# A change to a kernel

A Trainium2 kernel in Tile. Each change is traced through the code before it is run; then its result is given, and at the end why.

## The inputs

From the reference program:

~~~python
D_MODEL = 1024
BATCH = 1
SEQ = 1024
DEPTH = 2
DEC_BATCH = 8
DEC_SEQ = 1
PAST_LEN = 1024
PAGE_SIZE = 128
N_EVEN = (DEPTH + 1) // 2
N_ODD = DEPTH // 2
EPS = 1e-6
CONV_K = 4
ATT_HEADS = 8
ATT_HD = 64
ATT_W = ATT_HEADS * ATT_HD
ROT_DIM = ATT_HD // 4
ROPE_THETA = 500000.0
DILATION_PATTERNS = ((128, 1), (512, 4), (2048, 16))
WIN_MAX = max(w for w, _ in DILATION_PATTERNS)
SSD_HEADDIM = 64
SSD_INNER = D_MODEL
SSD_HEADS = SSD_INNER // SSD_HEADDIM
SSD_GROUPS = 2
SSD_STATE = 128
SSD_CHUNK = 128
SSD_CONV_CH = SSD_INNER + 2 * SSD_GROUPS * SSD_STATE
EVEN_SPLITS = (ATT_W, ATT_W, ATT_W, ATT_W, SSD_INNER, SSD_CONV_CH, SSD_HEADS)
EVEN_IN = sum(EVEN_SPLITS)
EVEN_MIX = ATT_W + SSD_INNER
MLSTM_INNER = 2 * D_MODEL
MLSTM_HEADS = 8
MLSTM_HD = MLSTM_INNER // MLSTM_HEADS
MLSTM_CHUNK = 128
ODD_SPLITS = (MLSTM_INNER, MLSTM_INNER, MLSTM_INNER, MLSTM_INNER, MLSTM_HEADS, MLSTM_HEADS, MLSTM_INNER)
ODD_IN = sum(ODD_SPLITS)
~~~

The reference program's inputs, by name, type and shape:

~~~text
x_prompt: float32 [1, 1024, 1024]
x_sample: float32 [8, 1, 1024]
cache_attn_k: float32 [1, 8, 1024, 8, 64]
cache_attn_v: float32 [1, 8, 1024, 8, 64]
state_ssd_conv: float32 [1, 8, 3, 1536]
state_ssd: float32 [1, 8, 16, 64, 128]
state_mlstm_conv: float32 [1, 8, 3, 4096]
state_mlstm_c: float32 [1, 8, 8, 256, 256]
state_mlstm_n: float32 [1, 8, 8, 256]
state_mlstm_m: float32 [1, 8, 8]
norm_w: float32 [2, 1024]
final_norm_w: float32 [1024]
w_in_even: float32 [1, 1024, 4624]
w_out_even: float32 [1, 1536, 1024]
ssd_conv_w: float32 [1, 4, 1536]
ssd_conv_b: float32 [1, 1536]
ssd_dt_bias: float32 [1, 16]
ssd_a_log: float32 [1, 16]
ssd_d: float32 [1, 16]
ssd_norm_w: float32 [1, 1024]
w_in_odd: float32 [1, 1024, 10256]
w_out_odd: float32 [1, 2048, 1024]
mlstm_conv_w: float32 [1, 4, 4096]
mlstm_conv_b: float32 [1, 4096]
mlstm_igate_b: float32 [1, 8]
mlstm_fgate_b: float32 [1, 8]
mlstm_norm_w: float32 [1, 2048]
~~~

## The kernel

This version passes the check below. Parts that the changes do not touch are left out, as marked.

~~~python
from collections import deque
from contextlib import ExitStack
import concourse.bass as bass
from concourse import mybir
F32 = mybir.dt.float32
F32R = mybir.dt.float32r
AF = mybir.ActivationFunctionType
ALU = mybir.AluOpType
AX = mybir.AxisListType
PSUM = bass.MemoryType.PSUM
DRAM = bass.MemoryType.DRAM
T = 1032
NP = 1024
NS = 8
CH = 344
W1 = 388
VC = 258
KB = 3
SLABS0 = 15
SLABS1 = 15
PS_MM = 3
EPS = 1e-6
PIECES = ((0, 128), (128, 128), (256, 256), (512, 520))
LOG1P = [1.0, 1.0 / 3, 1.0 / 5, 1.0 / 7, 1.0 / 9, 1.0 / 11, 1.0 / 13, 1.0 / 15]
def body(ctx, tc, I, O):
    nc = tc.nc
    V, A, G, PE = nc.vector, nc.scalar, nc.gpsimd, nc.tensor
    mult, add, sub, mx, mn = ALU.mult, ALU.add, ALU.subtract, ALU.max, ALU.min
    load = nc.sync.dma_start
    store = nc.sync.dma_start
    def pool(name, bufs=1, stack=ctx, **kw):
        return stack.enter_context(tc.tile_pool(name=name, bufs=bufs, **kw))
    gcst = pool("gcst")
    smg = pool("smg", 2)
    xpool = pool("xpool", 16)
    rawp = pool("rawp", 3)
    tmpp = pool("tmpp", 4)
    ps = pool("ps", 4, space=PSUM)
    dr = pool("dr", 1, space=DRAM)
    cur = {}
    def scope(tag, slabs):
        st = ctx.enter_context(ExitStack())
        cur["stack"] = st
        cur["cst"] = pool("cst" + tag, 1, st)
        cur["sm"] = pool("sm" + tag, 2, st)
        cur["slab"] = pool("slab" + tag, slabs, st)
        return st
    def S(name, dt=F32):
        return cur["slab"].tile([128, 1040], dt, tag="S", name=name)
    def XS(name, dt=F32R):
        return xpool.tile([128, 1040], dt, tag="X", name=name)
    def EP(name, dt=F32):
        return cur["ep"].tile([128, 1040], dt, tag="E", name=name)
    def SM(name, shape, bufs=2, dt=F32):
        return cur["sm"].tile(shape, dt, tag=name, name=name, bufs=bufs)
    def R(name, shape, bufs=2):
        return SM(name, shape, bufs, F32R)
    def MM(name="mm"):
        return ps.tile([128, 512], F32, tag="mm", name=name, bufs=PS_MM)
    def X(name="ax"):
        return ps.tile([128, 512], F32, tag="ax", name=name, bufs=8 - PS_MM)
    def TMP(name="tmp"):
        return tmpp.tile([128, 520], F32, tag="tmp", name=name)
    def D(name, shape):
        return dr.tile(shape, F32, name=name)
    def C(name, shape, src=None, p=None):
        t = (p or cur["cst"]).tile(shape, F32, name=name)
        if src is not None:
            load(t, src)
        return t
    def split(hi, lo, src, eng=V):
        A.copy(hi, src)
        eng.tensor_tensor(lo, src, hi.bitcast(F32), sub)
    def wsplit(src, n, th, tl, eng=V):
        raw = rawp.tile([128, 1040], F32, tag="raw", name="raw")
        load(raw[:, :n], src)
        split(th[:, :n], tl[:, :n], raw[:, :n], eng)
        return th, tl
    def mm3(out, terms):
        n = 3 * len(terms)
        i = 0
        for ah, al, bh, bl in terms:
            for l, r in ((ah, bh), (ah, bl), (al, bh)):
                PE.matmul(out, l, r, start=i == 0, stop=i == n - 1)
                i += 1
    class Weights:
        def __init__(self, srcs, engs=(V,), first=()):
            self.engs = deque(engs)
            self.first = deque(first)
            self.srcs = deque(srcs)
            self.ready = deque()
        def fetch(self):
            if self.srcs:
                src, n = self.srcs.popleft()
                p = cur["w"]
                th = p.tile([128, 1024], F32R, tag="wh", name="wh")
                tl = p.tile([128, 1024], F32R, tag="wl", name="wl")
                eng = self.first.popleft() if self.first else self.engs[0]
                self.ready.append(wsplit(src, n, th, tl, eng))
                self.engs.rotate(-1)
        def next(self, ahead=1):
            while len(self.ready) <= ahead and self.srcs:
                self.fetch()
            return self.ready.popleft()
    def proj_c(w, xh, xl, c):
        p = MM("pf")
        cs = slice(c * CH, (c + 1) * CH)
        terms = []
        for k in range(8):
            ws = slice(k * 128, (k + 1) * 128)
            terms.append((w[0][:, ws], w[1][:, ws], xh[k][:, cs], xl[k][:, cs]))
        mm3(p[:, :CH], terms)
        return p
    layer0 = scope("0", SLABS0)
    xs0 = []
    def x_load(c0, n):
        kk = 1024 // min(n, 512)
        tiles = [S(f"x{c0}").rearrange("p (j t) -> p j t", j=kk)[:, :, :n] if n == 520 else S(f"x{c0}")[:, : kk * n].rearrange("p (j t) -> p j t", j=kk) for _ in range(8 // kk)]
        for j, t in enumerate(tiles):
            load(t, I["xT"][:, j * kk : j * kk + kk, c0 : c0 + n])
        xs0.append(lambda k: tiles[k // kk][:, k % kk])
    x_load(*PIECES[0])
    ident = C("ident", [128, 128], I["ident"], gcst)
    normw = C("normw", [128, 2, 8], I["normw"], gcst)
    ones = C("ones", [128, 128], None, gcst)
    G.memset(ones, 1.0)
    mhalf = C("mhalf", [128, 16], None, gcst)
    G.memset(mhalf, -0.5)
    def blocks(n):
        w = 65 if n == 260 else 128
        return w, [(o, min(w, n - o)) for o in range(0, n, w)]
    def stat_r(accs, n, scale, post):
        p = X("pst")
        r = smg.tile([128, 8], F32, tag="str", name="str")
        w, bl = blocks(n)
        for j, (o, m) in enumerate(bl):
            for i, acc in enumerate(accs):
                PE.matmul(p[:m, j : j + 1], acc[:, o : o + m], ones[:, 0:1], start=i == 0, stop=i == len(accs) - 1)
        nb = n // w
        for m, js in ((w, slice(0, nb)), (n % w, slice(nb, nb + 1))):
            if m:
                rs = r[:m, js]
                V.tensor_scalar(rs, p[:m, js], scale, EPS, mult, add)
                G.tensor_tensor(rs, rs, mhalf[:m, js], ALU.pow)
                if post != 1.0:
                    V.tensor_scalar(rs, rs, post, None, mult)
        return r
    def r_bcast(r, n):
        out = []
        for j, (o, m) in enumerate(blocks(n)[1]):
            if o % 512 == 0:
                p = X("prb")
                out.append((o, min(512, n - o), p))
            dg = smg.tile([128, 128], F32, tag="dg", name="dg")
            V.tensor_scalar(dg[:m, :m], ident[:m, :m], r[:m, j : j + 1], None, mult)
            PE.matmul(p[:, o % 512 : o % 512 + m], ones[:m, :], dg[:m, :m], start=True, stop=True)
        return out
    def hsum(acc, src, first, dve=False):
        q = acc if first else TMP("sq")[:, : src.shape[-1]]
        if dve:
            V.tensor_tensor(q, src, src, mult)
        else:
            A.activation(q, src, AF.Square)
        if not first:
            V.tensor_tensor(acc, acc, q, add)
    def scaled(t, src, wcol, pbs):
        for o, w, p in pbs:
            V.scalar_tensor_tensor(t[:, o : o + w], src[:, o : o + w], wcol, p[:, :w], mult, mult)
    def sink(src, wcol, pbs, hi, lo, eng=V, xs=None):
        scaled(src, src, wcol, pbs)
        split(hi, lo, src, eng)
        if xs is not None:
            split(xs[:, 0:8], xs[:, 8:16], src[:, 512:520])
    def pairs(tiles):
        return lambda k, c0, w: tiles[k // 2][:, (k % 2) * 520 + c0 : (k % 2) * 520 + c0 + w]
    def gate_c(w, xh, xl, c, dst):
        p = proj_c(w, xh, xl, c)
        th = TMP("gth")
        A.activation(th[:, :CH], p[:, :CH], AF.Tanh, scale=0.5)
        V.scalar_tensor_tensor(dst, th[:, :CH], 1.0, p[:, :CH], add, mult)
    def conv_c(w, xh, xl, c, raw, samp):
        p = proj_c(w, xh, xl, c)
        if c < 2:
            A.copy(raw[:, 3 + c * CH : 3 + (c + 1) * CH], p[:, :CH])
        else:
            A.copy(raw[:, 3 + 2 * CH : 3 + NP], p[:, : CH - 8])
            V.tensor_copy(samp, p[:, CH - 8 : CH])
    def conv_tail(raw, o, w4, b1, tail):
        V.tensor_scalar(o[:, :NP], raw[:, 0:NP], w4[:, 0:1], b1, mult, add)
        for j in range(1, 4):
            V.scalar_tensor_tensor(o[:, :NP], raw[:, j : j + NP], w4[:, j : j + 1], o[:, :NP], mult, add)
        G.tensor_scalar(tail, raw[:, NP : NP + 3], 1.0, None, mult)
        A.activation(raw[:, :NP], o[:, :NP], AF.Tanh)
        V.scalar_tensor_tensor(o[:, :NP], raw[:, :NP], 1.0, o[:, :NP], add, mult)
    def conv_raw(raw=None):
        raw = S("craw") if raw is None else raw
        G.memset(raw[:, 0:3], 0.0)
        return raw
    def conv_sample(raws, hist, w, b, n, outconv):
        y = SM("csy", [128, n, 8], 1)
        t = SM("cst", [128, n, 8], 1)
        def wb(j):
            return w[:, :, j : j + 1].broadcast_to([128, n, 8])
        V.tensor_tensor(y, hist[:, :, 0, :], wb(0), mult)
        for j in range(1, 4):
            src = hist[:, :, j, :] if j < 3 else raws
            V.tensor_tensor(t, src, wb(j), mult)
            V.tensor_tensor(y, y, t, add)
        V.tensor_tensor(y, y, b.unsqueeze(2).broadcast_to([128, n, 8]), add)
        A.activation(t, y, AF.Tanh)
        V.scalar_tensor_tensor(t, t, 1.0, y, add, mult)
        store(outconv[:, :, 0:2, :], hist[:, :, 1:3, :])
        store(outconv[:, :, 2, :], raws)
        return t
    def softplus_neg(x, n, neg):
        sp = TMP("sp")
        a, e, u = (sp[:, j * 144 : j * 144 + n] for j in range(3))
        A.activation(e, x, AF.Abs)
        A.activation(e, e, AF.Exp, scale=-1.0)
        V.tensor_scalar(a, e, 2.0, None, add)
        V.reciprocal(a, a)
        V.tensor_tensor(e, e, a, mult)
        V.tensor_tensor(u, e, e, mult)
        V.tensor_scalar(a, u, LOG1P[7], None, mult)
        for c in LOG1P[6:0:-1]:
            V.scalar_tensor_tensor(a, a, c, u, add, mult)
        V.scalar_tensor_tensor(a, a, LOG1P[0], e, add, mult)
        if neg:
            V.tensor_scalar(x, x, 0.0, None, mn)
            V.scalar_tensor_tensor(x, a, -2.0, x, mult, add)
        else:
            V.tensor_scalar(x, x, 0.0, None, mx)
            V.scalar_tensor_tensor(x, a, 2.0, x, mult, add)
    xh = [XS(f"xh{k}") for k in range(8)]
    xl = [XS(f"xl{k}") for k in range(8)]
    w1stack = ctx.enter_context(ExitStack())
    w1p = pool("w1p", 5, w1stack)
    def w1_fetch(g, j):
        th = w1p.tile([128, 2 * W1], F32R, tag="w1h", name="w1h")
        tl = w1p.tile([128, 2 * W1], F32R, tag="w1l", name="w1l")
        return wsplit(I["w1"][g, j], 2 * W1, th, tl, (V, G)[j % 2])
    w1q = deque((g, j) for g in range(4) for j in range(4))
    w1r = deque()
    bg = deque()
    def bpump(n):
        for _ in range(n):
            if bg:
                bg.popleft()()
    def xn0_piece(i, c0, n):
        cs = slice(c0, c0 + n)
        box = {}
        def square(k):
            x = xs0[i](k)
            if i == 0:
                if k < 2:
                    box.setdefault("acc", []).append(TMP("acc")[:, :n])
                hsum(box["acc"][k % 2], x, k < 2, k % 2 == 1)
                return
            if k == 0:
                box["acc"] = [TMP("acc")[:, :n]]
            hsum(box["acc"][0], x, k == 0)
        def stat():
            box["r"] = stat_r(box["acc"], n, 1.0 / 1024, 1.0)
        def bcast():
            box["p"] = r_bcast(box["r"], n)
        def out(k):
            sink(xs0[i](k), normw[:, 0, k : k + 1], box["p"], xh[k][:, cs], xl[k][:, cs], (V, G)[k % 2])
        bg.extend(lambda k=k: square(k) for k in range(8))
        bg.extend([stat, bcast])
        bg.extend(lambda k=k: out(k) for k in range(8))
    for i, (c0, n) in enumerate(PIECES):
        xn0_piece(i, c0, n)
    bpump(8)
    for _ in range(2):
        w1r.append(w1_fetch(*w1q.popleft()))
    x_load(*PIECES[1])
    for _ in range(2):
        w1r.append(w1_fetch(*w1q.popleft()))
    for p in PIECES[2:]:
        x_load(*p)
    bpump(10)
    blkT = C("blkT", [16, 128], I["blkT"], gcst)
    tri = C("tri", [128, 128], I["tri"], gcst)
    fnw = C("fnw", [128, 8], I["fnw"], gcst)
    rot_c = C("rot_c", [128, 9, 16], I["rot_c"])
    rot_s = C("rot_s", [128, 9, 16], I["rot_s"])
    amask = S("amask")
    load(amask[:, :512], I["amask"])
    dtr = C("dtr", [128, 9, 16])
    G.memset(dtr, 0.0)
    scw = C("scw", [128, 12, 4], I["scw"])
    scb = C("scb", [128, 12], I["scb"])
    G.tensor_scalar(scw, scw, 0.5, None, mult)
    G.tensor_scalar(scb, scb, 0.5, None, mult)
    dsk = C("dsk", [128, 8], I["dsk"])
    snw = C("snw", [128, 8], I["snw"])
    qd = D("qd", [8, 512])
    kd = D("kd", [8, 512])
    vd = D("vd", [8, 512])
    ad = D("ad", [4, 128, NP])
    zd = D("zd", [12, 128, T])
    qT = [None] * 4
    kT = [None] * 4
    vt = [None] * 4
    side = deque()
    def pump(n=1):
        for _ in range(n):
            if side:
                side.popleft()()
    att_state = {}
    vc = [None] * 4
    vcd = [D(f"vcd{g}", [1024, 128]) for g in range(4)]
    def att_load(g):
        vv = vt[g][:, :1024].rearrange("p (b f) -> p b f", b=8)
        store(vcd[g].rearrange("(b p) f -> p b f", p=128), vv)
        store(O["av"].rearrange("(b p) f -> p b f", p=128)[:, :, g * 128 : g * 128 + 128], vv)
        vc[g] = S("vc")
        load(vc[g][:, :1024].rearrange("p (b q) -> p b q", b=2), vcd[g].rearrange("(b p r) f -> p b (r f)", b=2, r=4))
    def att_block(b, j):
        if j < 4:
            i = 4 * b + j
            n = 128 if i == 0 else 256
            return slice(128 * i, 128 * i + 128), slice(128 * i + 128 - n, 128 * i + 128), n, amask[:, 256 - n : 256]
        r = j - 4
        n = 128 * (b + 1)
        return slice(512 * b + r, 512 * b + 512, 4), slice(r, 512 * (b + 1), 4), n, amask[:, 512 - n : 512]
    def att_a(u, g, b, j):
        if j == 0:
            u["s"] = SM("ast", [128, 2, 4, 2, 2])
            u["P"] = []
        if j % 4 == 0:
            u["P"].append([S("P"), S("P")])
        qs, ks, n, mask = att_block(b, j)
        kind, x = divmod(j, 4)
        pp = []
        for h in range(2):
            hs = slice(h * 64, h * 64 + 64)
            p = X("pS")
            PE.matmul(p[:, :n], qT[g][hs, qs], kT[g][hs, ks], start=True, stop=True)
            pp.append(p)
        for h in range(2):
            P = u["P"][kind][h][:, x * 256 : x * 256 + n]
            st = u["s"][:, kind, x, h]
            V.tensor_tensor_reduce(P, pp[h][:, :n], mask, scale=1.0, scalar=1e30, op0=add, op1=mn, accum_out=st[:, 0:1])
            A.activation(P, P, AF.Exp, bias=st[:, 0:1], scale=-1.0, accum_out=st[:, 1:2])
    def att_x(u, g, b):
        own = u["s"]
        oth = u["o"] = SM("aot", [128, 2, 4, 2, 2])
        dst = D(f"sx{g}{b}", [2, 512, 4])
        store(dst[0].rearrange("(i p) v -> p i v", p=128), own[:, 0].rearrange("p i h v -> p i (h v)"))
        store(dst[1].rearrange("(p r) v -> p r v", r=4), own[:, 1].rearrange("p i h v -> p i (h v)"))
        load(oth[:, 0].rearrange("p i h v -> p i (h v)"), dst[1].rearrange("(i p) v -> p i v", p=128))
        load(oth[:, 1].rearrange("p i h v -> p i (h v)"), dst[0].rearrange("(p r) v -> p r v", r=4))
    def att_f(u, g, b):
        own, oth = (t.rearrange("p k i h v -> p (k i h) v") for t in (u["s"], u["o"]))
        t = SM("aft", [128, 4, 16])
        V.tensor_tensor(t[:, 2], own[:, :, 0], oth[:, :, 0], mn)
        V.tensor_tensor(t[:, 0], t[:, 2], own[:, :, 0], sub)
        V.tensor_tensor(t[:, 1], t[:, 2], oth[:, :, 0], sub)
        A.activation(t[:, 0:2], t[:, 0:2], AF.Exp)
        V.tensor_tensor(t[:, 2], t[:, 0], own[:, :, 1], mult)
        V.tensor_tensor(t[:, 3], t[:, 1], oth[:, :, 1], mult)
        V.tensor_tensor(t[:, 2], t[:, 2], t[:, 3], add)
        V.reciprocal(t[:, 2], t[:, 2])
        V.tensor_tensor(t[:, 0], t[:, 0], t[:, 2], mult)
        u["f"] = t[:, 0].rearrange("p (k i h) -> p k i h", k=2, h=2)
    def att_b(u, g, b, j):
        kind, x = divmod(j, 4)
        _, _, n, _ = att_block(b, j)
        if j == 0:
            u["po"] = X("pO")
        po = u["po"]
        pt = X("pT")
        for h in range(2):
            P = u["P"][kind][h][:, x * 256 : x * 256 + n]
            V.tensor_scalar(P, P, u["f"][:, kind, x, h : h + 1], None, mult)
            for k in range(0, n, 128):
                PE.transpose(pt[:, h * n + k : h * n + k + 128], P[:, k : k + 128], ident)
        PT = TMP("PT")
        if j % 2:
            A.copy(PT[:, : 2 * n], pt[:, : 2 * n])
        else:
            V.tensor_copy(PT[:, : 2 * n], pt[:, : 2 * n])
        nk = n // 128
        for k in range(nk):
            for h in range(2):
                if kind == 0:
                    o = (4 * b + x + 1 - nk + k) * 128
                    v = vt[g][:, o + h * 64 : o + h * 64 + 64]
                    qs = slice(x * 128, x * 128 + 128)
                else:
                    o = (k * 4 + x) * 128
                    v = vc[g][:, o + h * 64 : o + h * 64 + 64]
                    qs = slice(x, 512, 4)
                PE.matmul(po[h * 64 : h * 64 + 64, qs], v, PT[:, h * n + k * 128 : h * n + k * 128 + 128], start=j + k == 0, stop=j == 7 and k == nk - 1)
        if j == 7:
            t = TMP("at")
            A.copy(t[:, :512], po)
            store(ad[g][:, 512 * b : 512 * b + 512], t[:, :512])
    attq = deque()
    units = []
    for g in range(4):
        for b in range(2):
            u = {}
            prev = units[-1] if units else None
            ag = [lambda u=u, g=g, b=b, j=j: att_a(u, g, b, j) for j in range(8)]
            ag.append(lambda u=u, g=g, b=b: att_x(u, g, b))
            bq = prev[1] if prev else []
            bq_self = [lambda u=u, g=g, b=b: att_f(u, g, b)] + [lambda u=u, g=g, b=b, j=j: att_b(u, g, b, j) for j in range(8)]
            units.append((u, bq_self))
            seq = ag[:4] + bq[:5]
            for i in range(5):
                seq += ag[4 + i : 5 + i] + bq[5 + i : 6 + i]
            attq.append((g, seq))
    attq = deque((g, f) for g, seq in attq for f in seq)
    attq.extend((3, f) for f in units[-1][1])
    def att_pump(n, limit):
        for _ in range(n):
            if attq and attq[0][0] < limit:
                attq.popleft()[1]()
    def qkv_block(g, b, wp):
        m = 128 if b < 8 else 8
        c0 = b * 128
        p = MM("pq")
        terms = []
        for k in range(8):
            wv = slice((k % 2) * W1, (k % 2) * W1 + W1)
            terms.append((xh[k][:, c0 : c0 + m], xl[k][:, c0 : c0 + m], wp[k // 2][0][:, wv], wp[k // 2][1][:, wv]))
        mm3(p[:m, :W1], terms)
        qk = SM("qk", [128, 4, 64], 3)
        A.copy(qk[:m].rearrange("p a b -> p (a b)"), p[:m, 0:256])
        V.tensor_copy(dtr[:m, b, 4 * g : 4 * g + 4], p[:m, 384:388])
        ra = SM("ra", [128, 4, 16])
        cb = rot_c[:m, b : b + 1, :].broadcast_to([m, 4, 16])
        s1 = rot_s[:m, b : b + 1, 0:8].broadcast_to([m, 4, 8])
        s2 = rot_s[:m, b : b + 1, 8:16].broadcast_to([m, 4, 8])
        G.tensor_tensor(ra[:m, :, 0:8], qk[:m, :, 8:16], s1, mult)
        G.tensor_tensor(ra[:m, :, 8:16], qk[:m, :, 0:8], s2, mult)
        G.tensor_tensor(qk[:m, :, 0:16], qk[:m, :, 0:16], cb, mult)
        G.tensor_tensor(qk[:m, :, 0:16], qk[:m, :, 0:16], ra[:m], add)
        if b < 8:
            V.tensor_copy(vt[g][:, c0 : c0 + 128], p[:, 256:384])
            store(O["ak"][c0 : c0 + 128, g * 128 : g * 128 + 128], qk[:, 2:4, :].rearrange("p a b -> p (a b)"))
            return qk
        gs = slice(g * 128, g * 128 + 128)
        vs = SM("vs", [8, 128])
        A.copy(vs, p[:8, 256:384])
        store(O["aks"][:, gs], qk[:8, 2:4, :].rearrange("p a b -> p (a b)"))
        store(O["avs"][:, gs], vs)
        store(qd[:, gs], qk[:8, 0:2, :].rearrange("p a b -> p (a b)"))
        store(kd[:, gs], qk[:8, 2:4, :].rearrange("p a b -> p (a b)"))
        store(vd[:, gs], vs)
    def qk_T(g, b, qk):
        c0 = b * 128
        pt = X("pqk")
        for j in range(2):
            PE.transpose(pt[:, j * 128 : j * 128 + 128], qk[:, 2 * j : 2 * j + 2, :].rearrange("p a b -> p (a b)"), ident)
        A.activation(qT[g][:, c0 : c0 + 128], pt[:, 0:128], AF.Copy, scale=-0.125)
        V.tensor_copy(kT[g][:, c0 : c0 + 128], pt[:, 128:256])
    for g in range(4):
        while len(w1r) < 4:
            w1r.append(w1_fetch(*w1q.popleft()))
        wp = [w1r.popleft() for _ in range(4)]
        qT[g], kT[g], vt[g] = S("qT"), S("kT"), S("vt")
        prev = None
        for b in range(9):
            qk = qkv_block(g, b, wp)
            if prev is not None:
                qk_T(g, b - 1, prev)
            prev = qk
            if b == 7 and w1q:
                w1r.append(w1_fetch(*w1q.popleft()))
            att_pump(4, g)
            if g == 0 and b < 4:
                bpump((18, 18, 9, 9)[b])
        att_load(g)
    w1stack.close()
    wstack0 = ctx.enter_context(ExitStack())
    cur["w"] = pool("wp0", 2, wstack0)
    cur["ep"] = pool("ep0", 3, wstack0)
    eap = pool("eap", 2, wstack0)
    wq0 = Weights([(I["wf"][f], 1024) for f in range(24)])
    dtb = C("dtb", [128, 16], I["dtb"].partition_broadcast(128))
    alog = C("alog", [128, 16], I["alog"].partition_broadcast(128))
    dtf = dtr.rearrange("p a b -> p (a b)")
    dta = C("dta", [128, 9, 16])
    dtaf = dta.rearrange("p a b -> p (a b)")
    acum = C("acum", [128, 128])
    nacum = C("nacum", [128, 128])
    wl = C("wl", [128, 128])
    dec = C("dec", [128, 128])
    acd = D("acd", [128, 128])
    def dt_prep():
        V.tensor_tensor(dtr, dtr, dtb.unsqueeze(1).broadcast_to([128, 9, 16]), add)
        softplus_neg(dtf, 144, False)
        A.activation(alog, alog, AF.Exp)
        V.tensor_scalar(alog, alog, -1.0, None, mult)
        V.tensor_tensor(dta, dtr, alog.unsqueeze(1).broadcast_to([128, 9, 16]), mult)
        pac = X("pac")
        PE.matmul(pac[:, 0:128], tri, dtaf[:, 0:128], start=True, stop=True)
        PE.matmul(pac[:, 128:256], ones, dtaf[:, 0:128], start=True, stop=True)
        PE.matmul(pac[:, 256:384], dtaf[:, 0:128], tri, start=True, stop=True)
        V.tensor_copy(acum, pac[:, 0:128])
        V.tensor_scalar(nacum, acum, -1.0, None, mult)
        V.tensor_tensor(wl, pac[:, 128:256], acum, sub)
        A.activation(wl, wl, AF.Exp)
        V.tensor_tensor(wl, wl, dtf[:, 0:128], mult)
        A.activation(dec, pac[:, 128:256], AF.Exp)
        act_sb = smg.tile([128, 128], F32, tag="dg", name="act_sb")
        V.tensor_copy(act_sb, pac[:, 256:384])
        store(acd, act_sb)
    decm = C("decm", [128, 129], I["decm"])
    q_b = C("q_b", [128, 64])
    k_b = C("k_b", [128, 64])
    v_b = C("v_b", [128, 64])
    dsc = C("dsc", [128, 129])
    dao = C("dao", [128, 66])
    attd = D("attd", [8, 512])
    asamp = C("asamp", [128, 4, 8])
    def dec_prep():
        for t, src in ((q_b, qd), (k_b, kd), (v_b, vd)):
            for hf in range(2):
                load(t[hf * 64 : hf * 64 + 64], src.rearrange("b (h d) -> (b h) d", d=64))
    def dec_k(j):
        t = EP("dk")
        load(t[:, :1024], I["ck"][:, j * 1024 : j * 1024 + 1024])
        tv = t[:, :1024].rearrange("p (a b) -> p a b", b=64)
        G.tensor_tensor(tv, tv, q_b.unsqueeze(1).broadcast_to([128, 16, 64]), mult)
        V.reduce_sum(dsc[:, j * 16 : j * 16 + 16], tv, AX.X)
    def dec_soft():
        t = SM("dnk", [128, 64], 1)
        V.tensor_tensor(t, q_b, k_b, mult)
        V.reduce_sum(dsc[:, 128:129], t, AX.X)
        V.scalar_tensor_tensor(dsc, dsc, 0.125, decm, mult, add)
        V.reduce_max(dao[:, 65:66], dsc, AX.X)
        nm_ = SM("dnm", [128, 1], 1)
        V.tensor_scalar(nm_, dao[:, 65:66], -1.0, None, mult)
        A.activation(dsc, dsc, AF.Exp, bias=nm_, accum_out=dao[:, 64:65])
    def dec_v(j):
        t = EP("dv")
        load(t[:, :1024], I["cv"][:, j * 1024 : j * 1024 + 1024])
        tv = t[:, :1024].rearrange("p (a b) -> p a b", b=128)
        G.tensor_tensor(tv, tv, dsc[:, 0:128].unsqueeze(1).broadcast_to([128, 8, 128]), mult)
        V.reduce_sum(dao[:, j * 8 : j * 8 + 8], tv, AX.X)
    def dec_fin():
        V.scalar_tensor_tensor(dao[:, 0:64], v_b, dsc[:, 128:129], dao[:, 0:64], mult, add)
        o2 = SM("do2", [64, 66], 1)
        load(o2, dao[64:128])
        e = SM("de", [64, 4], 1)
        V.tensor_tensor(e[:, 0:1], dao[0:64, 65:66], o2[:, 65:66], mx)
        V.tensor_tensor(e[:, 1:2], dao[0:64, 65:66], e[:, 0:1], sub)
        V.tensor_tensor(e[:, 2:3], o2[:, 65:66], e[:, 0:1], sub)
        A.activation(e[:, 1:3], e[:, 1:3], AF.Exp)
        V.tensor_scalar(o2[:, 0:65], o2[:, 0:65], e[:, 2:3], None, mult)
        V.scalar_tensor_tensor(o2[:, 0:65], dao[0:64, 0:65], e[:, 1:2], o2[:, 0:65], mult, add)
        V.reciprocal(e[:, 3:4], o2[:, 64:65])
        V.tensor_scalar(o2[:, 0:64], o2[:, 0:64], e[:, 3:4], None, mult)
        store(attd.rearrange("b (h d) -> (b h) d", d=64), o2[:, 0:64])
        o3 = TMP("do3")[:8, :512]
        load(o3, attd)
        att_state["o3"] = o3
    def dec_fin2():
        o3 = att_state["o3"]
        p = X("pda")
        for g in range(4):
            PE.transpose(p[:, g * 8 : g * 8 + 8], o3[:, g * 128 : g * 128 + 128], ident[:8, :8])
        V.tensor_copy(asamp.rearrange("p a b -> p (a b)"), p[:, 0:32])
    dq = deque([dec_prep])
    dq.extend(lambda j=j: dec_k(j) for j in range(8))
    dq.append(dec_soft)
    dq.extend(lambda j=j: dec_v(j) for j in range(8))
    dq.append(dec_fin)
    def rest():
        pass
    def dpump(n):
        for _ in range(n):
            if dq:
                dq.popleft()()
    scs = C("scs", [128, 12, 3, 8], I["scs"])
    xbs = C("xbs", [128, 12, 8])
    cvo = C("cvo", [128, 12, 3])
    xbc = []
    for f in range(12):
        w = wq0.next()
        raw = conv_raw()
        o = S("cout")
        for c in range(3):
            conv_c(w, xh, xl, c, raw, xbs[:, f])
            if f < 6:
                att_pump(2, 4)
            if f > 3:
                dpump(1)
        conv_tail(raw, o, scw[:, f], scb[:, f : f + 1], cvo[:, f])
        xbc.append(o)
        if f == 5:
            att_pump(80, 4)
        if f == 7:
            dt_prep()
    xy, bc = xbc[:8], xbc[8:]
    store(O["sconv"], cvo)
    st = C("ssdst", [128, 1040])
    ssd_state = {}
    def ssd_prep(c, g):
        tok = slice(c * 128, c * 128 + 128)
        g0 = c * 16 + g * 8
        E = EP("sE")[:, :1024]
        load(E, acd[g0 : g0 + 8, :].rearrange("h i -> (h i)").partition_broadcast(128))
        Ev = E.rearrange("p (h i) -> p h i", h=8)
        Bt, Ct = bc[g], bc[2 + g]
        ea = None
        if c > 0:
            ea = eap.tile([128, 512], F32, tag="ea", name="ea")
            for u in range(2):
                src = acd[g0 : g0 + 8, :].rearrange("(j u) i -> u j i", u=2)[u]
                load(ea[u * 64 : u * 64 + 64].rearrange("p (j i) -> p j i", j=4), src.partition_broadcast(64))
        G.affine_select(Ev, Ev, [[0, 8], [1, 128]], ALU.is_ge, -1e30, base=0, channel_multiplier=-1)
        for h in range(8):
            A.activation(Ev[:, h], Ev[:, h], AF.Exp, bias=nacum[:, g0 + h : g0 + h + 1])
        if c > 0:
            A.activation(ea, ea, AF.Exp)
        pc = X("pcb")
        PE.matmul(pc[:, 0:128], Bt[:, tok], Ct[:, tok], start=True, stop=True)
        PE.transpose(pc[:, 128:256], Bt[:, tok], ident)
        V.tensor_tensor(Ev, Ev, pc[:, 0:128].unsqueeze(1).broadcast_to([128, 8, 128]), mult)
        bt = SM("sbt", [128, 128])
        A.copy(bt, pc[:, 128:256])
        px = X("pxt")
        for j in range(4):
            PE.transpose(px[:, j * 128 : j * 128 + 128], xy[4 * g + j][:, tok], ident)
        xx = S("sx")
        gi = slice(g0, g0 + 8)
        xd = xx[:, 0:512].rearrange("p (h d) -> p h d", h=8)
        xw = xx[:, 512:1024].rearrange("p (h d) -> p h d", h=8)
        pxv = px.rearrange("p (h d) -> p h d", h=8)
        V.tensor_tensor(xd, pxv, dtf[:, gi].unsqueeze(2).broadcast_to([128, 8, 64]), mult)
        V.tensor_tensor(xw, pxv, wl[:, gi].unsqueeze(2).broadcast_to([128, 8, 64]), mult)
        ssd_state[c, g] = (Ev, ea, bt, xx, xd)
    def ssd_main(c, g):
        tok = slice(c * 128, c * 128 + 128)
        gi = slice(c * 16 + g * 8, c * 16 + g * 8 + 8)
        Ev, ea, bt, xx, xd = ssd_state.pop((c, g))
        py = X("py")
        for j in range(4):
            for hh in range(2):
                h = 2 * j + hh
                o = py[hh * 64 : hh * 64 + 64, j * 128 : j * 128 + 128]
                PE.matmul(o, xd[:, h], Ev[:, h], start=True, stop=True)
        if c > 0:
            pi = X("pi")
            for j in range(4):
                PE.matmul(pi[:, j * 128 : j * 128 + 128], st[:, g * 512 + j * 128 : g * 512 + j * 128 + 128], bc[2 + g][:, tok], start=True, stop=True)
        pl = X("psl")
        PE.matmul(pl, bt, xx[:, 512:1024], start=True, stop=True)
        sg = st[:, g * 512 : g * 512 + 512]
        if c > 0:
            V.tensor_tensor(ea, pi, ea, mult)
        if c == 0:
            V.tensor_copy(sg, pl)
        else:
            sv = sg.rearrange("p (h d) -> p h d", h=8)
            V.tensor_tensor(sv, sv, dec[:, gi].unsqueeze(2).broadcast_to([128, 8, 64]), mult)
            V.tensor_tensor(sg, sg, pl, add)
        for j in range(4):
            f = 4 * g + j
            V.scalar_tensor_tensor(xy[f][:, tok], xy[f][:, tok], dsk[:, f : f + 1], py[:, j * 128 : j * 128 + 128], mult, add)
            if c > 0:
                G.tensor_tensor(xy[f][:, tok], xy[f][:, tok], ea[:, j * 128 : j * 128 + 128], add)
    x_b = C("x_b", [128, 64])
    y_b = C("y_b", [128, 64])
    BC_b = C("BC_b", [128, 256])
    B_b, C_b = BC_b[:, 0:128], BC_b[:, 128:256]
    dsc2 = C("dsc2", [128, 4])
    sxd = D("sxd", [64, 128])
    sdd = D("sdd", [8, 32])
    syd = D("syd", [8, 1024])
    def dss_prep():
# ... lines 677 to 684 left out
        t2 = smg.tile([128, 128], F32, tag="dg", name="dst2")[:64]
# ... lines 686 to 700 left out
    def dss_step(j):
# ... lines 702 to 705 left out
        for u in range(2):
            o = TMP("dso")[:, :512]
            ov = o.rearrange("p (a b) -> p a b", b=128)
            tu = t[:, u * 512 : u * 512 + 512]
# ... lines 710 to 715 left out
    def dss_fin():
        V.scalar_tensor_tensor(y_b, x_b, dsc2[:, 2:3], y_b, mult, add)
        store(syd.rearrange("b (h d) -> (b h) d", d=64), y_b)
    def dss_load():
        o3 = rawp.tile([128, 1040], F32, tag="raw", name="so3")[:8, :1024]
        load(o3, syd)
        att_state["o3"] = o3
    def dss_fin2():
        o3 = att_state["o3"]
        p = X("psy")
        for f in range(8):
            PE.transpose(p[:, f * 8 : f * 8 + 8], o3[:, f * 128 : f * 128 + 128], ident[:8, :8])
        for f in range(8):
            V.tensor_copy(xy[f][:, NP:T], p[:, f * 8 : f * 8 + 8])
# ... lines 730 to 735 left out
    def mix_y(hv, alloc):
        n = 520 if hv else 512
        c0 = 512 * hv
        box = {}
        zs = deque()
        def zload(f):
            z = TMP("zl") if hv else eap.tile([128, 512], F32, tag="ea", name="zl")
            load(z[:, :n], zd[f, :, c0 : c0 + n])
            zs.append(z)
        def gate(f):
            y = xy[f][:, c0 : c0 + n]
            if f == 0:
                zload(0)
            if f < 7:
                zload(f + 1)
            V.tensor_tensor(y, y, zs.popleft()[:, :n], mult)
            if f == 0:
                box["acc"] = SM("yac", [128, 520], 1)[:, :n]
            hsum(box["acc"], y, f == 0)
        def stat():
            box["r"] = stat_r([box["acc"]], n, 0.25 / 1024, 0.5)
        def bcast():
            box["p"] = r_bcast(box["r"], n)
        def out(k):
            if k % 2 == 0:
                for u in range(2):
                    yop[hv][u].append(alloc(k // 2, u))
            hi, lo = (pairs(yop[hv][u])(k, 0, n) for u in range(2))
            sink(xy[k][:, c0 : c0 + n], snw[:, k : k + 1], box["p"], hi, lo)
        bg.extend(lambda f=f: gate(f) for f in range(8))
        bg.extend([rest, rest, stat, rest, bcast])
        bg.extend(lambda k=k: out(k) for k in range(8))
    def mix_att(hv, src, ps_):
        n = 520 if hv else 512
        for p in ps_:
            for u in range(2):
                aop[hv][u].append(XS("ao"))
            r, hi, lo = (t.rearrange("p (j t) -> p j t", j=2)[:, :, :n] for t in (src(p), aop[hv][0][p], aop[hv][1][p]))
            split(hi, lo, r)
    def out_f(wq, nk, ops, hv, res, dst, done=None):
        n = 520 if hv else 512
        r = TMP("res")
        load(r[:, :n], res)
        if dst is None:
            dst = r
        pieces = ((0, 264, MM("po")), (264, 256, X("po"))) if hv else ((0, 512, MM("po")),)
        def mms(i, wt, piece):
            c0, m, p = piece
            w, o = wt
            ah, al = (ops[hv][u](i, c0, m) for u in range(2))
            ws = slice(o, o + 128)
            for q, (wt, at) in enumerate(((w[0], ah), (w[0], al), (w[1], ah))):
                PE.matmul(p[:, :m], wt[:, ws], at, start=i == 0 and q == 0, stop=i == nk - 1 and q == 2)
        def evac(piece):
            c0, m, p = piece
            V.tensor_tensor(dst[:, c0 : c0 + m], p[:, :m], r[:, c0 : c0 + m], add)
# ... lines 792 to 813 left out
    def wstream(wts):
        st_ = {"n": 0}
        def get(i):
            if st_["n"] % 8 == 0:
                st_["w"] = wts.next()
            o = (st_["n"] % 8) * 128
            st_["n"] += 1
            return st_["w"], o
        return get
    sq = deque((c, g) for c in range(8) for g in range(2))
    pend = deque()
    def ssd_pump(n=1):
        for _ in range(n):
            if sq:
                k = sq.popleft()
                ssd_prep(*k)
                pend.append(k)
            if len(pend) > 1 or (pend and not sq):
                ssd_main(*pend.popleft())
# ... lines 833 to 835 left out
    for f in range(12):
# ... lines 837 to 847 left out
        for c in range(3):
            t = TMP("gz")
            c0 = c * CH
            if f >= 8:
                a = TMP("al")
                n = min(CH, NP - c0)
                load(a[:, :n], ad[f - 8, :, c0 : c0 + n])
# ... lines 855 to 872 left out
            if c > 0:
                n = max(512 - c0, 0)
                V.scalar_tensor_tensor(t[:, n:CH], t[:, n:CH], 0.5, a[:, n:CH], mult, mult)
                store(zd[f][:, c0 + n : c0 + CH], t[:, n:CH])
            bpump(2)
    bpump(40)
    mix_att(0, lambda p: gA[p], (0, 1))
    def operand(hv, u):
        def f(i, c0, w):
            if i < 8:
                return pairs(yop[hv][u])(i, c0, w)
            return pairs(aop[hv][u])(i - 8, c0, w)
        return f
    xsm = gcst.tile([128, 8, 16], F32R, name="xsm")
    hacc = st
    xh1, xl1 = [], []
    def xn1_piece(hv, src):
        n = 520 if hv else 512
        c0 = 512 * hv
        box = {}
        def stat():
            box["r"] = stat_r([hacc[:, hv * 520 : hv * 520 + n]], n, 1.0 / 1024, 1.0)
        def bcast():
            box["p"] = r_bcast(box["r"], n)
        def out(k):
            if hv == 0:
                xh1.append(XS(f"yh{k}"))
                xl1.append(XS(f"yl{k}"))
            hi, lo = (t[k][:, c0 : c0 + n] for t in (xh1, xl1))
            sink(src(k)[:, :n], normw[:, 1, k : k + 1], box["p"], hi, lo, G if hv and k % 4 < 3 else V, xsm[:, k] if hv else None)
        bg.extend([stat, bcast])
        bg.extend(lambda k=k: out(k) for k in range(8))
    def h1_reload(k):
        t = eap.tile([128, 512], F32, tag="ea", name="h1r")
        load(t, h1d[k][:, 0:512])
        return t
    def attB(p):
        r = rawp.tile([128, 1040], F32, tag="raw", name="atB")
        load(r.rearrange("p (j t) -> p j t", j=2), zd[8 + 2 * p : 10 + 2 * p, :, 512:T].rearrange("j p t -> p j t"))
        return r
# ... lines 913 to 915 left out
    for hv in range(2):
# ... lines 917 to 920 left out
        for f in range(8):
# ... lines 922 to 925 left out
            if hv == 0:
                if f == 0:
                    mix_y(1, lambda k, u: S("mh", F32R))
                if f < 7:
                    bpump(4)
                if f in (4, 6):
                    mix_att(1, attB, (f // 2 - 2,))
            elif f == 1:
                xn1_piece(0, h1_reload)
            if hv and f > 1:
                bpump(2)
    xn1_piece(1, lambda k: pairs(h1)(k, 0, 520))
    bpump(40)
    xh, xl = xh1, xl1
    wstack0.close()
# ... lines 941 to 944 left out
    gb = C("gb", [128, 16], I["gb"].partition_broadcast(128))
    wgr = TMP("wgr")[:, :128].rearrange("p (a b) -> p a b", b=16)
    load(wgr, I["wg"])
    wgs = cur["cst"].tile([128, 8, 32], F32R, name="wgs")
# ... lines 949 to 976 left out
    def gates_c(c):
        p = MM("pg")
        cs = slice(c * CH, (c + 1) * CH)
        for k in range(8):
            PE.matmul(p[:32, :CH], wgs[:, k], xh[k][:, cs], start=k == 0, stop=False)
            PE.matmul(p[:32, :CH], wgs[:, k], xl[k][:, cs], start=False, stop=k == 7)
        A.copy(g32[:32, cs], p[:32, :CH])
    def gates():
# ... lines 985 to 1006 left out
        PE.transpose(pa[:64, 0:128], av, ident)
        gp = [TMP("gp")[:64, :128] for j in range(2)]
        V.tensor_copy(gp[0], pa[:64, 0:128])
        for j in range(7):
# ... lines 1011 to 1027 left out
        V.tensor_scalar(gmax, gmax, mpc, None, mx)
        nmu = TMP("nmu")[:64, :128]
        V.tensor_scalar(nmu, gmax, -1.0, None, mult)
        store(mud[0], nmu)
# ... lines 1032 to 1055 left out
    def head_norm(x, d, m, half):
        V.reciprocal(d[:, 1:2], d[:, 0:1])
        if half != 1.0:
            V.tensor_scalar(d[:, 1:2], d[:, 1:2], half, None, mult)
        bs = SM("mbs", [128, 8], 3)[:m]
        V.bn_stats(bs[:, 0:6], x)
        V.bn_aggr(bs[:, 6:8], bs[:, 0:6])
        V.tensor_scalar(d[:, 2:3], bs[:, 7:8], d[:, 1:2], d[:, 1:2], mult, mult)
        G.tensor_scalar(d[:, 2:3], d[:, 2:3], EPS, None, add)
        G.tensor_tensor(d[:, 2:3], d[:, 2:3], mhalf[:m, 0:1], ALU.pow)
        G.tensor_tensor(d[:, 2:3], d[:, 2:3], d[:, 1:2], mult)
        V.tensor_scalar(x, x, bs[:, 6:7], d[:, 2:3], sub, mult)
    def ml_prep(hd, c):
# ... lines 1069 to 1071 left out
        E = SM("mE", [128, 128], 3)
# ... lines 1073 to 1130 left out
    def ml_out(hd, c):
        h = hd["h"]
        tok = slice(c * 128, c * 128 + 128)
        x = hd["x", c]
        pH = X("mH")
        for j in range(2):
            PE.transpose(pH[:, j * 128 : j * 128 + 128], x[:, j * 128 : j * 128 + 128], ident)
        hT = SM("mhT", [128, 2, 128])
        for j in range(2):
            V.scalar_tensor_tensor(hT[:, j], pH[:, j * 128 : j * 128 + 128], mnw[:, 2 * h + j : 2 * h + j + 1], hd["z"][j][:, tok], mult, mult)
        store(hTd[2 * h : 2 * h + 2, :, tok].rearrange("j p t -> p j t"), hT)
    def dml_group(g):
        v32 = SM("v32", [16, 264], 1)
        o32 = SM("o32", [16, 256], 1)
        v2 = TMP("v2")[:16, :512].rearrange("p (j e) -> p j e", j=2)
        for j, t in ((0, v32), (1, o32)):
            load(t[:, 0:256], svo[0, j, g].rearrange("b h e -> (b h) e"))
# ... lines 1148 to 1192 left out
        def fin():
            pr = X("pdr")
            PE.matmul(pr[:16, 0:258], blk, num[:, 0:258], start=True, stop=True)
            d = SM("dd32", [16, 6], 1)
            V.tensor_copy(d[:, 4:6], pr[:16, 256:258])
            V.tensor_scalar(d[:, 0:1], d[:, 4:5], -1.0, d[:, 5:6], mult, mx)
            V.tensor_tensor(d[:, 0:1], d[:, 0:1], d[:, 4:5], mx)
            A.activation(o32, o32, AF.Tanh, scale=0.5)
            V.scalar_tensor_tensor(o32, o32, 1.0, pr[:16, 0:256], add, mult)
            head_norm(o32, d, 16, 0.5)
        def fin2():
            ph = X("pdh")
            for j in range(2):
                PE.transpose(ph[:, j * 16 : j * 16 + 16], o32[:, j * 128 : j * 128 + 128], ident[:16, :16])
            for h2 in range(2):
                for j in range(2):
                    t_ = 2 * (2 * g + h2) + j
                    pv = ph[:, j * 16 : j * 16 + 16].rearrange("p (b h) -> p h b", h=2)[:, h2]
                    V.scalar_tensor_tensor(hss[:, t_], pv, mnw[:, t_ : t_ + 1], szs[:, t_], mult, mult)
# ... lines 1212 to 1215 left out
    def wv_fetch(n):
        for _ in range(n):
            h, j = wvp.popleft()
            wvr.append(wsplit(I["wvo"][h, j], 1024, S("wvh", F32R), S("wvl", F32R), G))
    def vo_block(hd, c, wv):
# ... lines 1221 to 1235 left out
        else:
            for k in range(8):
                o = (k % 2) * 512
                for u in range(2):
                    PE.matmul(p[:16], xsm[:, k], wv[k // 2][u][:, o : o + 512], start=k == 0 and u == 0, stop=k == 7 and u == 1)
            vo8 = TMP("vo8")[:, :512]
            A.copy(vo8[:16], p[:16])
            for u in range(2):
                for j in range(2):
                    store(svo[u, j, g, :, h2], vo8[u * 8 : u * 8 + 8, j * 256 : j * 256 + 256])
    def mstage(hd, c):
        if c < 8:
            ml_prep(hd, c)
        if 1 <= c <= 8:
            ml_main(hd, c - 1)
        if 2 <= c <= 9:
            ml_out(hd, c - 2)
    def head_end(hd):
        h = hd["h"]
        for j in range(2):
            store(O["mc"][h, j * 128 : j * 128 + 128], hd["C"][:, j, 0:256])
        V.tensor_scalar(nout[:, 2 * h : 2 * h + 2], hd["C"][:, :, 256], 0.5, None, mult)
    tail = deque()
    for h in range(8):
# ... lines 1260 to 1262 left out
        for jj in range(2):
            if h == 0 and jj == 0:
                wts = [wq1.next(1), wq1.next(0)]
                raws = [conv_raw(rawp.tile([128, 1040], F32, tag="raw", name="craw")) for _ in range(2)]
# ... lines 1267 to 1307 left out
        for c in range(9):
            vo_block(hd, c, wv)
            if c == 1:
                p = X("pms")
                PE.transpose(p[:32, 0:128], t.rearrange("p a b -> p (a b)"), ident)
                t2 = TMP("mst2")[:32, :128]
                V.tensor_copy(t2, p[:32, 0:128])
                for j in range(4):
                    store(sqk[j // 2, g, :, h2, (j % 2) * 128 : (j % 2) * 128 + 128], t2[j * 8 : j * 8 + 8])
            mstage(hd, c)
        tail.append(lambda hd=hd: mstage(hd, 9))
        tail.append(lambda hd=hd: head_end(hd))
# ... lines 1320 to 1323 left out
    def hT_load(hv, ks):
        for k in ks:
            r = S("hld") if hv else rawp.tile([128, 1040], F32, tag="raw", name="hld")
            rv = r.rearrange("p (j t) -> p j t", j=2)
            load(rv[:, :, :512], hTd[2 * k : 2 * k + 2, :, 512 * hv : 512 * hv + 512].rearrange("j p t -> p j t"))
            hld.append(rv)
# ... lines 1330 to 1352 left out
    yacc = S("yacc")
    box = {}
    def fin_norm(hv, o, n, sq=[]):
        c0 = 512 * hv + o
        y2 = box[hv]
        bx = {}
        def stat():
            bx["r"] = stat_r([yacc[:, hv * 520 + o : hv * 520 + o + n]] + sq, n, 1.0 / 1024, 1.0)
        def bcast():
            bx["p"] = r_bcast(bx["r"], n)
        def one(k):
            if k % 2 == 0:
                bx["t"] = S("fin")
            t = bx["t"].rearrange("p (j t) -> p j t", j=2)[:, :, :n]
            scaled(t[:, k % 2], pairs(y2)(k, o, n), fnw[:, k : k + 1], bx["p"])
            if k % 2:
                store(O["yT"][:, k - 1 : k + 1, c0 : c0 + n], t)
        return [stat, bcast] + [lambda k=k: one(k) for k in range(8)]
    def last(dst, o, n):
        sq = TMP("sq")[:, :n]
        A.activation(sq, dst[:, o : o + n], AF.Square)
        return fin_norm(1, o, n, [sq])
    ops = [[pairs(m) for m in mixA], [pairs(m) for m in mixB]]
    wst = wstream(wqf)
    for hv in range(2):
        n = 520 if hv else 512
        c0 = 512 * hv
        y2 = box[hv] = []
        for f in range(8):
            if f % 2 == 0:
                y2.append(S("y2"))
            dst = pairs(y2)(f, 0, n)
            if hv and f == 7:
                bpump(40)
                out_f(wst, 16, ops, hv, h1d[f][:, c0 : c0 + n], dst, last)
                continue
            out_f(wst, 16, ops, hv, h1d[f][:, c0 : c0 + n], dst)
            hsum(yacc[:, hv * 520 : hv * 520 + n], dst, f == 0)
            pump(2)
            bpump(2)
            if hv == 0 and f == 5:
                hT_load(1, range(3))
# ... lines 1395 to 1406 left out
def host_inputs(inp):
# ... lines 1408 to 1412 left out
    def cols(v, n):
        return c(v.reshape(n, 128).T)
# ... lines 1415 to 1425 left out
    def ftiles(w):
        k, n = w.shape
        return w.reshape(k // 128, 128, n // 128, 128).transpose(2, 1, 0, 3).reshape(n // 128, 128, k)
# ... lines 1429 to 1438 left out
    d["ddp"] = c(np.tile(dd, 8).reshape(128, 1))
# ... lines 1440 to 1449 left out
    def count(dist):
        return ((dist >= 0) & (dist <= 128)).astype(int) + ((dist >= 0) & (dist <= 512) & (dist % 4 == 0)) + ((dist >= 0) & (dist <= 2048) & (dist % 16 == 0))
    def lnc(dist):
        n = count(dist)
        return np.where(n > 0, np.log(np.maximum(n, 1)), -1e30).astype(f32)
# ... lines 1455 to 1497 left out
OUTS = {
# ... lines 1499 to 1545 left out
def kernel(**inputs):
# ... lines 1547 to 1553 left out
    for n, a in arrays.items():
        feed["in_" + n] = a
        I[n] = nc.dram_tensor("in_" + n, a.shape, F32, kind="ExternalInput").ap()
    for n, shape in OUTS.items():
        O[n] = nc.dram_tensor("out_" + n, shape, F32, kind="ExternalOutput").ap()
# ... lines 1559 to 1563 left out
~~~

## The check

Each version is built for the chip and then run in the instruction-level simulator with its race detector on. The run must end, and the outputs must be finite and agree with the reference within bounds. A version can fail by a data race, a semaphore race, a deadlock, NaN or inf, wrong values, a read of memory that it has not written, or a refusal by the build. The simulator fills memory that was never written with NaN and refuses most reads of bytes that still belong to an earlier tile. Tile gives a tile its slot at its first write; tiles of one tag take their slots in the order in which the code first writes them, while other ready work may be reordered; a deadlock over slots is found when the kernel is built.

## Change 1, to the kernel above

~~~diff
--- before.py
+++ after.py
@@ -20,7 +20,7 @@
 SLABS1 = 15
 PS_MM = 3
 EPS = 1e-6
-PIECES = ((0, 128), (128, 128), (256, 256), (512, 520))
+PIECES = ((0, 256), (256, 256), (512, 520))
 LOG1P = [1.0, 1.0 / 3, 1.0 / 5, 1.0 / 7, 1.0 / 9, 1.0 / 11, 1.0 / 13, 1.0 / 15]
 def body(ctx, tc, I, O):
     nc = tc.nc
@@ -252,8 +252,9 @@
         def square(k):
             x = xs0[i](k)
             if i == 0:
-                if k < 2:
-                    box.setdefault("acc", []).append(TMP("acc")[:, :n])
+                if k == 0:
+                    t = S("acc")
+                    box["acc"] = [t[:, :n], t[:, 512 : 512 + n]]
                 hsum(box["acc"][k % 2], x, k < 2, k % 2 == 1)
                 return
             if k == 0:
@@ -472,7 +473,7 @@
                 w1r.append(w1_fetch(*w1q.popleft()))
             att_pump(4, g)
             if g == 0 and b < 4:
-                bpump((18, 18, 9, 9)[b])
+                bpump((10, 13, 13, 0)[b])
         att_load(g)
     w1stack.close()
     wstack0 = ctx.enter_context(ExitStack())
~~~

### Trace

1. Hunks, in order.
   - Hunk 1: `PIECES` goes from four entries to three, `(0, 256), (256, 256), (512, 520)`. It touches `x_load`, the S tiles, the `xs0` indices and the number of `bg` entries.
   - Hunk 2: for piece 0 the two accumulators move from two `tmp` tiles to one S slab, columns `[:256]` and `[512:768]`.
   - Hunk 3: the `bpump` counts in group 0 become `(10, 13, 13, 0)`.

2. Shapes in `x_load`. For n = 256, `kk = 1024 // min(n, 512)` is 4, so two tiles are made. Each uses `[:, : kk * n]` = 1024 of 1040 columns, viewed as 4 x 256. The load for j = 0 takes k 0 to 3 and for j = 1 takes k 4 to 7, columns c0 to c0+256. For n = 520, kk is 2 and there are four tiles, as before. `tiles[k // kk][:, k % kk]` gives k = 5 tile 1, row 1, which is correct.

3. Is every piece loaded, and under the right index? `x_load(*PIECES[0])`, `x_load(*PIECES[1])` and `for p in PIECES[2:]` load 0, 1 and 2 in order. `xs0` then holds three entries, and `xn0_piece` is queued for i = 0, 1, 2. The first `bpump(8)` runs only the squares of piece 0, already loaded. Columns covered are 0-256, 256-512 and 512-1032, that is T.

4. The new accumulators. At k = 0, `t = S("acc")` and `box["acc"]` gets both views. `hsum` with `first` true for k < 2 writes: k = 0 `A.activation(q, src, AF.Square)` into `[:256]`, and k = 1 V mult into `[512:768]`. k = 2 to 7 add a `TMP("sq")[:, :256]` into view k % 2. Both views are written before `stat` reads them; columns 256-511 are never read. `S` defaults to F32, so `acc[:, o : o + m]` is the same kind of stationary operand as before, read from SBUF, with V and A writing SBUF. Legal.

5. Does the pump drain at the right moments? Entries: 3 x 18 = 54. Used: 8 + 10 before the loop, then 10 + 13 + 13 = 36; total 54.
   - Before b = 0, piece 0 is complete (8 squares, stat, bcast, 8 outs), so columns 0-256 serve blocks 0 and 1.
   - After b = 0: piece 1's squares, stat and bcast.
   - After b = 1: its 8 outs plus 5 squares of piece 2. Block 2 reads columns 256-384, emitted by then.
   - After b = 2: 3 squares, stat, bcast, 8 outs of piece 2. Block 4 starts at 512 and block 8 ends at 1032; all written earlier.

   The queue is empty afterwards, so later `bpump` calls see the same entries as before.

6. Can S slots deadlock? First writes: x0 two, acc one, x256 two, x512 four, amask one, then vt, qT, kT, then vc: 14 of 15 slots without any release. Group 1's three tiles, with the two `P` slabs first written between its vt and its qT and kT, need four releases. The acc slab ends at piece 0's `stat` and the x0 slabs at its outs, all emitted before the loop; none waits on a group 1 tile. By block 3 of group 0 every x slab has its last reader emitted. The score slabs `P` begin only with `att_pump(4, 1)`. No cycle.

7. `tmp` slots: four. Piece 2's `TMP("acc")` stays live across block 2, between its fifth and sixth squares. `qkv_block` and `qk_T` take no `tmp` tile, and `att_pump(4, 0)` runs nothing. One acc plus rotating `sq` fits.

8. PSUM banks: 3 MM and 5 X. The new lifetime is piece 1's `prb`, written after b = 0 and read by outs after b = 1, spanning block 1 and `qk_T(0, 0)`. X order: pst0, prb0, pst1, prb1, pqk0: five, then pqk1 takes pst0's slot, long read. The outs need only V, A and G work emitted after pqk0 and wait on nothing later. For n = 256, `blocks` gives offsets 0 and 128; `if o % 512 == 0` makes one `prb`, and the two matmuls fill columns 0-255 that `scaled` reads as `p[:, :w]`, w = 256. Piece 0's two accumulation matmuls of each `stat_r` column finish before the next column starts.

9. `stat_r` at n = 256: nb = 2, `n % w` = 0, so the second pass is skipped; `r` columns 0 and 1 are filled and read by `r_bcast`. The `str` tile is written and consumed in the same pump call, and `dg` is transient. Closed.

10. Ordering. Every new access is to a pool tile, so Tile's dependencies put the waits in. The Trainium skill on VectorE warns that same-engine read-after-write needs a semaphore; Tile emits those here, as no critical block is used. Pool sizes are unchanged, so there is no space growth. Left-out lines such as `host_inputs` do not show the layout of xT; the indexing form is the same.

11. Weighing. No fault is met. The riskiest access is block 2's read of columns 256-384, closed by the 13 at b = 1 covering all eight outs of piece 1; next is the acc slab, closed by the count of 14 in 15. The forecast is that the version passes with the same numbers within rounding.

Verdict before the run: it passes the check (chance of passing: 95 in 100).

### Result

The version passed the check.

## Why change 1 passed

A near version read memory that it had not written, or went out of bounds:

~~~text
RuntimeError: Attempt to read data for sbuf tensor xh0_94 (id: 11) accessed memory that's uninitialized
~~~

From that version to this one:

~~~diff
--- before.py
+++ after.py
@@ -21,5 +21,5 @@
 PS_MM = 3
 EPS = 1e-6
-PIECES = ((0, 128), (128, 128), (256, 256), (512, 520))
+PIECES = ((0, 256), (256, 256), (512, 520))
 LOG1P = [1.0, 1.0 / 3, 1.0 / 5, 1.0 / 7, 1.0 / 9, 1.0 / 11, 1.0 / 13, 1.0 / 15]
 def body(ctx, tc, I, O):
@@ -253,6 +253,7 @@
             x = xs0[i](k)
             if i == 0:
-                if k < 2:
-                    box.setdefault("acc", []).append(TMP("acc")[:, :n])
+                if k == 0:
+                    t = S("acc")
+                    box["acc"] = [t[:, :n], t[:, 512 : 512 + n]]
                 hsum(box["acc"][k % 2], x, k < 2, k % 2 == 1)
                 return
@@ -473,5 +474,5 @@
             att_pump(4, g)
             if g == 0 and b < 4:
-                bpump((14, 14, 13, 13)[b])
+                bpump((10, 13, 13, 0)[b])
         att_load(g)
     w1stack.close()
~~~

The decisive place is the end-of-block pump in group 0. The rule, from the code: each `qkv_block` must come after the outs of the piece holding its columns, because a read emitted before its write carries no dependency on it.

Three pieces give 54 entries, 18 run before the loop. `bpump((10, 13, 13, 0)[b])` then runs piece 1's squares, stat and bcast after b = 0, and its 8 outs plus 5 squares after b = 1. The remaining 13 follow b = 2. Blocks 0 and 1 use piece 0, blocks 2 and 3 piece 1, blocks 4 to 8 piece 2, so each read follows its write.

The near version kept four pieces (72 entries) with `(14, 14, 13, 13)`. After b = 0 it had only 4 of piece 1's 8 outs, so block 1 read `xh[4]` to `xh[7]` columns 128 to 255 unwritten. After b = 1 it ran 4 + 8 + 2 entries, so no out of piece 2 stood before block 2's read of columns 256 to 383. The message names `xh0_94`, which fits block 2 and not block 1, whose first four outs were emitted. Likely block 2's matmul, waiting for no such write, ran ahead; the message gives no columns. The passing kernel before the change was protected by `(18, 18, 9, 9)`: a full piece before each of blocks 1 and 2.

The trace in hindsight. Step 5 decided it: 18 + 36 = 54 entries, with piece 1's outs all emitted before block 2. Recounts agree: 14 first S writes against 15 slots, five X tiles before `pqk1`, one accumulator live across block 2. The result settles the slot doubt of step 6 and the bank-slot doubt of step 8, since the build found no deadlock; chip behaviour was not run. Step 10 rested partly on the left-out `host_inputs` for the layout of `xT`.

To carry over. When a change alters the pieces of a queued producer or its pump counts, count the entries emitted before each consumer block and check that every out covering its columns is among them. A total that drains the queue does not show this: the near version's total also matched.
